# A change to a kernel

A Trainium2 kernel in Tile for eight cores. Each change is traced through the code before it is run; then its result is given, and at the end why.

## The inputs

From the reference program:

~~~python
D_MODEL = 1024
BATCH = 1
SEQ = 512
DEPTH = 1
GDN_HEADS = 8
GDN_HEAD_DIM = 128
GDN_WIDTH = GDN_HEADS * GDN_HEAD_DIM
CONV_WIDTH = 4
GDN_CHUNK = 64
FOX_HEADS = 16
FOX_HEAD_DIM = 64
FOX_WIDTH = FOX_HEADS * FOX_HEAD_DIM
FOX_BLOCK = 128
D_FF = -(-8 * D_MODEL // (3 * 256)) * 256
EPS = 1e-6
IN_SPLITS = (
    GDN_WIDTH, GDN_WIDTH, GDN_WIDTH,
    GDN_WIDTH,
    GDN_HEADS, GDN_HEADS,
    FOX_WIDTH, FOX_WIDTH, FOX_WIDTH,
    FOX_HEADS,
    FOX_WIDTH,
    D_MODEL, D_MODEL,
)
D_IN = sum(IN_SPLITS)
kernel_name = "hybrid_gdn_fox_gated_merge"
_drawn_inputs = setup_float32
def setup_float32(seed: int = 0) -> dict:
    key = jax.random.key(0)
    ks = jax.random.split(key, 20)
    f32 = jnp.float32
    def dense(k, fan_in, fan_out):
        return jax.random.normal(k, (DEPTH, fan_in, fan_out), f32) * fan_in ** -0.5
    def gain(k, n):
        return 1.0 + 0.02 * jax.random.normal(k, (DEPTH, n), f32)
    x = jax.random.normal(ks[0], (BATCH, SEQ, D_MODEL), f32)
    dt = jnp.exp(jax.random.uniform(ks[5], (DEPTH, GDN_HEADS), f32,
                                    minval=np.log(1e-3), maxval=np.log(1e-1)))
    return {
        "x": x,
        "norm_mix_w": gain(ks[1], D_MODEL),
        "w_in": dense(ks[2], D_MODEL, D_IN),
        "conv_w": jax.random.normal(ks[3], (DEPTH, CONV_WIDTH, 3 * GDN_WIDTH), f32) * CONV_WIDTH ** -0.5,
        "a_log": jnp.log(jax.random.uniform(ks[4], (DEPTH, GDN_HEADS), f32, minval=1.0, maxval=16.0)),
        "dt_bias": dt + jnp.log(-jnp.expm1(-dt)),
        "gdn_norm_w": gain(ks[6], GDN_HEAD_DIM),
        "fox_f_bias": jax.random.uniform(ks[7], (DEPTH, FOX_HEADS), f32, minval=1.0, maxval=4.0),
        "w_branch_a": dense(ks[8], GDN_WIDTH, D_MODEL),
        "w_branch_b": dense(ks[9], FOX_WIDTH, D_MODEL),
        "w_out": dense(ks[10], D_MODEL, D_MODEL),
        "norm_ffn_w": gain(ks[11], D_MODEL),
        "w_gate": dense(ks[12], D_MODEL, D_FF),
        "w_up": dense(ks[13], D_MODEL, D_FF),
        "w_down": dense(ks[14], D_FF, D_MODEL),
        "norm_final_w": 1.0 + 0.02 * jax.random.normal(ks[15], (D_MODEL,), f32),
    }
def setup_float32(seed=0):
    import zlib
    import numpy as np
    out = dict(_drawn_inputs(seed))
    spreads = {}
    factors = {'norm_mix_w': 4.354, 'gdn_norm_w': 8.0, 'norm_ffn_w': 13.378, 'norm_final_w': 8.189}
    for name, (base, spread) in spreads.items():
        noise = np.random.default_rng([zlib.crc32(name.encode()), seed]).standard_normal(out[name].shape)
        drawn = base * np.exp(spread * noise) if base else spread * noise
        out[name] = __import__('jax').numpy.asarray(drawn.astype(out[name].dtype))
    for name, factor in factors.items():
        out[name] = (out[name] * factor).astype(out[name].dtype)
    return out
def setup_inputs():
    return {k: jnp.asarray(v).astype(jnp.bfloat16) for k, v in setup_float32(0).items()}
~~~

## The kernel

This version passes the check below. Parts that the changes do not touch are left out, as marked.

~~~python
import numpy as np
import ml_dtypes
from concourse import mybir, bass
AF = mybir.ActivationFunctionType
OP = mybir.AluOpType
BF = mybir.dt.bfloat16
F32 = mybir.dt.float32
AX = ("core_a", "core_b", "hbm")
GRP = [list(range(8))]
def input_shard_spec():
    return {
        "w_gate": (None, None, AX),
        "w_up": (None, None, AX),
        "w_down": (None, AX, None),
        "a_log": (None, AX),
        "dt_bias": (None, AX),
        "fox_f_bias": (None, AX),
    }
def _consts():
    i = np.arange(128)
    ident = np.eye(128)
    triu = (i[:, None] <= i[None, :]).astype(np.float32)
# ... lines 23 to 31 left out
def kernel(tc, ins, outs):
# ... lines 33 to 36 left out
    V, A, PE, G = nc.vector, nc.scalar, nc.tensor, nc.gpsimd
# ... lines 38 to 41 left out
    def mm(o, l, r, start, stop, tr=False):
        return PE.matmul(o, l, r, start=start, stop=stop, skip_group_check=True, is_transpose=tr or None)
    def act(o, i, f, **k):
        return A.activation(o, i, f, **k)
    def table(name):
        A.preload_act_table_set(name)
    NLE, EXP = "natural_log_exp_and_others", "exp_and_others"
    ET = mybir.EngineType
    with tc.sbuf_pool(name="sb", bufs=1) as sb, tc.psum_pool(name="ps", bufs=1) as ps, \
            tc.manual_schedule(engines={ET.PE, ET.Activation, nc.vector.engine, nc.sync.engine}):
        def T(shape, dt, name, tag=None, bufs=None):
            tag = tag or SHARE.get(name)
            if tag is None:
                return sb.tile(shape, dt, name=name)
            return sb.tile(shape, dt, name=name, tag=tag, bufs=bufs or 1)
        SHARE = {}
# ... lines 58 to 68 left out
        def P(tag, shape, dt=F32):
            _n[0] += 1
            return ps.tile(shape, dt, name=f"{tag}{_n[0]}", tag=tag, bufs={"tu": 2, "w": 1, "y": 2, "x": 3}[tag])
# ... lines 72 to 95 left out
        def keep_warm(n):
            for _ in range(n):
                mm(warm[:], zero[:, 0:128], zero[:], True, True)
# ... lines 99 to 120 left out
        def load_w(name, off):
            t = T([128, 8, 128], BF, "w_" + name)
            nc.sync.dma_start(out=t[:], in_=w[:, bass.ds(pid * 128 + off, 128)].rearrange("(k p) c -> p k c", p=128))
            ws[name] = t
# ... lines 125 to 147 left out
        TRIU, SL, CM = big[:, 0, :], big[:, 1, :], big[:, 2, :]
        MASK = [big[:, 3 + i, :] for i in range(7)]
# ... lines 150 to 159 left out
        V.tensor_copy(cols[:, 0:8], pcl[:, 0:8])
        def flat(t):
            return t[:].rearrange("p a b -> p (a b)")
        def bcol(c, k, n=128):
            return c.unsqueeze(2).to_broadcast([128, k, n])
        pkh = [P("y", [128, 2, 128]) for _ in range(2)]
        def k_tile(i):
            for k in range(8):
                mm(pkh[i // 2][:, i % 2, :], ws["k"][:, k, :], xnT[i][:, k, :], i % 2 == 0 and k == 0, k == 7)
        dgs = []
        def x_scale(i):
            junk = T([128, 1024], BF, f"junk{i}")
            if i == 1:
                V.tensor_tensor_reduce(junk[:], xt[i][:], xt[i][:], 1.0, 0.0, OP.mult, OP.add, accum_out=ssx[:, i:i + 1])
            else:
                act(junk[:], xt[i][:], AF.Square, accum_out=ssx[:, i:i + 1])
            act(lnx[:, i:i + 1], ssx[:, i:i + 1], AF.Ln, scale=1.0 / 1024, bias=eps[:, 0:1])
            act(rsx[:, i:i + 1], lnx[:, i:i + 1], AF.Exp, scale=-0.5)
        def x_diag(i):
            dg = T([128, 128], BF, f"dg{i}", "dg", 2)
            V.tensor_scalar(dg[:], ident[:], rsx[:, i:i + 1], None, OP.mult)
            dgs.append(dg)
        def x_tr(i):
            pts = [P("x" if i % 2 == 0 else "tu", [128, 4, 128]) for _ in range(2)]
            for hh in range(2):
                for k in range(4):
                    mm(pts[hh][:, k, :], xt[i][:, (4 * hh + k) * 128:(4 * hh + k + 1) * 128], dgs[i][:], k == 0, True)
            return pts
        def x_ev(i, pts, hh, on_act):
            if on_act:
                for k in range(4):
                    act(xnT[i][:, 4 * hh + k, :], pts[hh][:, k, :], AF.Copy, scale=nmw[:, 4 * hh + k:4 * hh + k + 1])
            else:
                V.tensor_tensor(xnT[i][:, 4 * hh:4 * hh + 4, :], pts[hh][:], bcol(nmw[:, 4 * hh:4 * hh + 4], 4), OP.mult)
# ... lines 194 to 201 left out
        def g_tile(i):
            for k in range(8):
                mm(pg[:, i, :], xnT[i][:, k, :], w4[:, k, :], i == 0 and k == 0, k == 7)
# ... lines 205 to 230 left out
        p3 = x_tr(3)
        A.copy(pads["k"][:, 3:259], flat(pkh[0]))
        x_ev(3, p3, 0, False)
        x_ev(3, p3, 1, True)
        V.tensor_scalar(coef[:, 0:1], coef[:, 0:1], -1.0, None, OP.mult)
        pg = P("w", [128, 4, 4])
        k_tile(2)
# ... lines 238 to 243 left out
        id2 = T([128, 128], BF, "id2")
        G.tensor_scalar(id2[:], ident[:], 2.0, None, OP.mult)
        hgw = T([128, 1], F32, "hgw")
        G.tensor_scalar(hgw[:], gnw, 0.5, None, OP.mult)
        hnfw = T([128, 8], F32, "hnfw")
        G.tensor_scalar(hnfw[:], nfw, 0.5, None, OP.mult)
        fq = [T([128, 512], BF, f"fq{h}") for h in range(2)]
        G.memset(fq[0][64:128, :], 0.0)
        G.memset(fq[1][0:64, :], 0.0)
        VV = [T([128, 4, 128], BF, f"V{h}") for h in range(2)]
        G.memset(VV[0][:, :, 64:128], 0.0)
# ... lines 255 to 257 left out
        def proj_chunks(name, p, swap=False):
            for i in range(4):
                for k in range(8):
                    l, r = (xnT[i][:, k, :], ws[name][:, k, :]) if swap else (ws[name][:, k, :], xnT[i][:, k, :])
                    mm(p[:, i, :], l, r, i == 0 and k == 0, k == 7)
                if i < 3:
                    yield 0.55
# ... lines 265 to 271 left out
        nbr2 = T([128, 4], F32, "nbr2")
        rk = T([128, 4], F32, "rk")
        lt = T([128, 4, 128], BF, "lt")
        Uf = []
        q2k = {}
        def gates():
            g_tile(3)
            zt = T([128, 4, 4], F32, "zt")
            na = T([128, 4, 4], F32, "na")
            V.tensor_tensor(zt[:], pg[:], bias4[:].unsqueeze(1).to_broadcast([128, 4, 4]), OP.add)
            V.scalar_tensor_tensor(flat(na), flat(zt), -1.0, flat(zt), OP.mult, OP.min)
            act(na[:], na[:], AF.Exp)
            act(na[:], na[:], AF.Ln, bias=1.0)
            V.tensor_tensor(zt[:], zt[:], sgn[:], OP.mult)
            V.scalar_tensor_tensor(flat(zt), flat(zt), 0.0, flat(na), OP.max, OP.add)
            V.tensor_tensor(gt[:], zt[:], coef[:].unsqueeze(1).to_broadcast([128, 4, 4]), OP.mult)
            table(EXP)
            act(beta[:], gt[:, :, 1], AF.Exp)
            G.tensor_copy(ghl[:, 0, :, :], gt[:].rearrange("p n j -> p j n"))
            G.tensor_tensor(ghl[:, 1, :, :], gt[:].rearrange("p n j -> p j n"), ghl[:, 0, :, :], OP.subtract)
            V.tensor_tensor(gtri[:], TRIU.unsqueeze(1).to_broadcast([128, 4, 128]), bcol(gt[:, :, 0], 4), OP.mult)
        def gdn():
            k2 = T([128, 4, 128], BF, "c2_k")
            sqk = T([128, 4, 128], BF, "sqk")
            c2["k"] = k2
            th = T([128, 512], BF, "th_k")
            pad = pads["k"]
            V.tensor_copy(pad[:, 259:515], flat(pkh[1]))
            gates()
            pcs = []
            def kconv(h):
                pc = P("tu", [128, 2, 128])
                for j in range(4):
                    mm(flat(pc), diag[:, 4 + j, :], pad[:, 256 * h + j:256 * h + j + 256], j == 0, j == 3)
                pcs.append(pc)
            kconv(0)
            yield 0.3
# ... lines 309 to 313 left out
            for h in range(2):
                act(th[:, 256 * h:256 * h + 256], flat(pcs[h]), AF.Tanh, scale=0.5)
            act(dT[:], pd[:], AF.Exp)
            for h in range(2):
                sl = slice(256 * h, 256 * h + 256)
                V.scalar_tensor_tensor(flat(k2)[:, sl], th[:, sl], 1.0, flat(pcs[h]), OP.add, OP.mult)
                V.tensor_tensor(flat(sqk)[:, sl], flat(k2)[:, sl], flat(k2)[:, sl], OP.mult)
            pcol = P("y", [128, 5, 4])
            for i in range(2):
# ... lines 323 to 327 left out
                for s in (1, 2, 3):
                    mm(pcol[:, 3:5, s:4], ones[:], gf[:, :, 0:4 - s], False, i == 1 and s == 3)
            act(ecol[:], pcol[:, 0:3, :], AF.Exp)
            negc = T([128, 8], F32, "negc")
            act(negc[:].rearrange("p (h n) -> p h n", h=2), pcol[:, 3:5, :], AF.Copy, scale=-1.0)
            nc.sync.dma_start(out=cdram[:].rearrange("m p -> p m"), in_=negc[:], allow_slow_non_contiguous=True)
            for h in range(2):
                nc.sync.dma_start(out=cb[h][:], in_=cdram[4 * h:4 * h + 4, :].rearrange("(o m) p -> o (m p)", o=1).partition_broadcast(128))
            load_w("ma", 8224)
            load_w("mb", 9248)
            for h in range(2):
                nc.sync.dma_start(out=xm[32 * h:32 * h + 32, :], in_=x[bass.ds(pid * 32 + 256 * h, 32), :])
# ... lines 340 to 346 left out
            for f in range(3):
                n = 128 if f < 2 else 96
                nc.sync.dma_start(out=wd[0:n, f, :], in_=ins["w_down"][0][f * 128:f * 128 + n, :])
            yield 1.2
# ... lines 351 to 354 left out
            for n in range(4):
                mm(pG[:, n, :], k2[:, n, :], k2[:, n, :], n == 0, True)
            V.tensor_scalar(sk[:], pss[:], 4e-6, None, OP.add)
            V.reciprocal(r2[:], sk[:])
            V.scalar_tensor_tensor(nbr2[:], r2[:], -1.0, beta[:], OP.mult, OP.mult)
            G.tensor_tensor(rk[:], sk[:], half4[:], OP.pow)
            yield 0.6
            L = [None] + [T([128, 4, 128], BF, f"L{lv}") for lv in range(1, 7)]
            TUs = [[T([128, 4, 128], BF, f"tu{g}_{i}") for i in range(2)] for g in range(2)]
            idb = ident[:].unsqueeze(1).to_broadcast([128, 2, 128])
            for g in range(2):
# ... lines 366 to 369 left out
                V.tensor_tensor(U1, lt[:, gs, :], MASK[0].unsqueeze(1).to_broadcast([128, 2, 128]), OP.mult)
                V.tensor_tensor(U1, U1, idb, OP.add)
                for lv in (1, 2):
                    V.tensor_tensor(L[lv][:, gs, :], lt[:, gs, :], MASK[lv].unsqueeze(1).to_broadcast([128, 2, 128]), OP.mult)
# ... lines 374 to 376 left out
            TU = [P("tu", [128, 4, 128]) for _ in range(2)]
            for g in range(2):
                for c in range(2):
                    mm(TU[g][:, c, :], TUs[g][0][:, 2 + c, :], ident[:], c == 0, False)
                mm(TU[g][:, 2:4, :], ident[:], TUs[g][0][:, 2:4, :], False, False)
                (A.copy if g == 0 else V.tensor_copy)(TUs[g][0][:, 0:2, :], TU[g][:, 0:2, :])
                yield FILL
            for lv in range(1, 7):
                last = lv == 6
                Ys = [None, None]
                def ystage(g):
                    cur = TUs[g][(lv - 1) % 2]
                    pY = P("y", [128, 2, 128])
                    for c in range(2):
                        mm(pY[:, c, :], L[lv][:, 2 * g + c, :], cur[:, c, :], c == 0, True)
                    Y = T([128, 2, 128], BF, f"Y{lv}_{g}", f"Y{g}", 2)
                    (V.tensor_copy if g == 0 else A.copy)(Y[:], pY[:])
                    Ys[g] = Y
                def tstage(g):
                    cur, nxt, Y = TUs[g][(lv - 1) % 2], TUs[g][lv % 2], Ys[g]
                    for c in range(2):
                        if not last:
                            mm(TU[g][:, c, :], cur[:, 2 + c, :], Y[:, c, :], False, True)
                        mm(TU[g][:, 2 + c, :], Y[:, c, :], cur[:, 2 + c, :], False, True)
                    o = 2 if last else 0
                    (A.copy if g == 0 else V.tensor_copy)(nxt[:, o:4, :], TU[g][:, o:4, :])
                for st in (ystage, tstage):
                    for g in range(2):
                        st(g)
                        yield FILL
            Uf.extend(TUs[n // 2][0][:, 2 + n % 2, :] for n in range(4))
        FILL = 0.8
        hrinv = T([128, 4], F32, "hrinv")
        br = T([128, 4], F32, "br")
        esr = T([128, 4], F32, "esr")
        egb = T([128, 4, 128], BF, "egb")
        qe = T([128, 4, 128], BF, "qe")
        vk = T([128, 4, 2, 128], BF, "vk")
        kq = T([128, 4, 2, 128], BF, "kq")
        dTm = T([128, 4, 128], BF, "dTm")
        sq_q = T([128, 512], BF, "sq_q")
        zz = T([128, 512], BF, "zz")
        live = {}
        done = set()
        def proj(name, swap=False):
            def g():
                p = live[name] = P("x", [128, 4, 128])
                yield from proj_chunks(name, p, swap)
                yield 0.55
            return g
        def pad_ev(name):
            return lambda: A.copy(pads[name][:, 3:], flat(live[name]))
        def conv(s, name):
            def g():
                pc = live["c" + name] = P("x", [128, 512])
                for j in range(4):
                    mm(pc[:], diag[:, s * 4 + j, :], pads[name][:, j:j + 512], j == 0, j == 3)
                yield 1.05
            return g
        def conv_ev(name):
            def f():
                pc = live["c" + name]
                th = T([128, 512], BF, "th_" + name)
                act(th[:], pc[:], AF.Tanh, scale=0.5)
                o = c2[name] = T([128, 4, 128], BF, "c2_" + name)
                V.scalar_tensor_tensor(flat(o), th[:], 1.0, pc[:], OP.add, OP.mult)
            return f
        def trans(nm):
            def g():
                p = live["t" + nm] = P("w", [128, 4, 128], BF)
                for n in range(4):
                    mm(p[:, n, :], c2[nm][:, n, :], ident[:], True, True, tr=True)
                yield 0.27
            return g
        def pk_ev():
            V.scalar_tensor_tensor(hrinv[:], sk[:], 0.5, rk[:], OP.mult, OP.mult)
            V.tensor_tensor(br[:], beta[:], rk[:], OP.mult)
            V.tensor_tensor(esr[:], ecol[:, 1, :], rk[:], OP.mult)
            G.tensor_tensor(dTm[:], dT[:], TRIU.unsqueeze(1).to_broadcast([128, 4, 128]), OP.mult)
            V.tensor_tensor(vk[:, :, 1, :], live["tk"][:], bcol(ecol[:, 0, :], 4), OP.mult)
            V.tensor_tensor(kq[:, :, 0, :], live["tk"][:], bcol(esr[:], 4), OP.mult)
        def pv_ev():
            V.tensor_tensor(vk[:, :, 0, :], live["tv"][:], bcol(hrinv[:], 4), OP.mult)
            done.add("v")
        def pe():
            p = live["e"] = P("w", [128, 4, 128])
            mm(p[:], ones[:], gtri[:], True, True)
            yield 0.27
        def pe_ev():
            act(egb[:], live["e"][:], AF.Exp)
            G.tensor_tensor(qe[:], c2["q"][:], egb[:], OP.mult)
            G.tensor_tensor(sq_q[:], flat(c2["q"]), flat(c2["q"]), OP.mult)
            done.add("e")
        def pqk():
            p = live["qk"] = P("w", [128, 4, 128])
            for n in range(4):
                mm(p[:, n, :], c2["k"][:, n, :], c2["q"][:, n, :], n == 0, True)
            yield 0.27
        def pqk_ev():
            for n in range(4):
                V.scalar_tensor_tensor(kq[:, n, 1, :], live["qk"][:, n, :], rk[:, n:n + 1], dTm[:, n, :], OP.mult, OP.mult)
            done.add("qk")
        fkT = T([128, 512], BF, "fkT")
        def fk_ev():
            A.copy(fkT[:], flat(live["fk"]))
        def fq_ev():
            p = live["fq"]
            act(fq[0][0:64, :], flat(p)[0:64], AF.Copy, scale=0.125)
            act(fq[1][64:128, :], flat(p)[64:128], AF.Copy, scale=0.125)
        def fv_ev():
            p = live["fv"]
            for h in range(2):
                A.copy(VV[h][:, :, 64 * h:64 * h + 64], p[:, :, 64 * h:64 * h + 64])
        def z_ev():
            p = live["z"]
            thz = T([128, 512], BF, "thz")
            act(thz[:], flat(p), AF.Tanh, scale=0.5)
            V.scalar_tensor_tensor(zz[:], thz[:], 1.0, flat(p), OP.add, OP.mult)
            done.add("z")
        def fo_ev():
            tho = live["tho"] = T([128, 512], BF, "tho")
            act(tho[:], flat(live["fo"]), AF.Tanh, scale=0.5)
        pkb = T([128, 8, 2, 64], BF, "pkb")
        pkm = T([128, 8, 64], BF, "pkm")
        pka = T([128, 8, 64], BF, "pka")
        def ma_ev():
            act(pkb[:, :, 1, :].rearrange("p s (h f) -> p h s f", h=2), flat(live["ma"]).rearrange("p (h s f) -> p h s f", h=2, s=8), AF.Tanh, scale=0.5)
            table(NLE)
        def mb_ev():
            V.tensor_copy(pkm[:].rearrange("p s (h f) -> p h s f", h=2), flat(live["mb"]).rearrange("p (h s f) -> p h s f", h=2, s=8))
        def pipe(items):
            pend = None
            for it in items:
                g, ev = it if isinstance(it, tuple) else (it, None)
                first = True
                for c in g():
                    if first and pend:
                        pend()
                        pend = None
                    first = False
                    yield c
                pend = ev
            if pend:
                pend()
        nmx = T([128, 2, 4], F32, "nmx")
        sm = T([128, 2, 4], F32, "sm")
        rsm = T([128, 2, 4], F32, "rsm")
        PT = T([128, 2, 4, 512], BF, "PT")
        pms = {}
        def fS(n):
            W = 128 * (n + 1)
            def g():
                if W <= 256:
                    st = P("x", [128, 2, 256])
                for h in range(2):
                    s = st[:, h, :] if W <= 256 else P("x", [128, 512])[:]
                    live["s", h] = s
                    mm(s[:, 0:W], fq[h][:, n * 128:n * 128 + 128], fkT[:, 0:W], h == 0 or W > 256, False)
                    mm(s[:, n * 128:W], ident[:], CM, False, True)
                yield 0.3 + 0.135 * n
            def ev():
                for h in range(2):
                    s = live["s", h]
                    so = T([128, 512], F32, f"so{h}{n}", "so", 2)
                    V.tensor_tensor_reduce(so[:, 0:W], s[:, 0:W], cb[h][:, 0:W], -1.0, 1e30, OP.add, OP.min, accum_out=nmx[:, h, n:n + 1])
                    Pm = pms[h] = T([128, 512], BF, f"P{h}{n}", "Pm", 3)
                    act(Pm[:, 0:W], so[:, 0:W], AF.Exp, scale=-1.0, bias=nmx[:, h, n:n + 1], accum_out=sm[:, h, n:n + 1])
                for h in range(2):
                    V.reciprocal(rsm[:, h, n:n + 1], sm[:, h, n:n + 1])
                    V.tensor_scalar(pms[h][:, 0:W], pms[h][:, 0:W], rsm[:, h, n:n + 1], 0.5, OP.mult, OP.mult)
            return g, ev
        def fP(n):
            W = 128 * (n + 1)
            def g():
                pp = live["pp"] = P("w", [128, 2, 4, 128], BF)
                for h in range(2):
                    for m in range(n + 1):
                        mm(pp[:, h, m, :], pms[h][:, m * 128:m * 128 + 128], ident[:], True, True, tr=True)
                yield 0.14 * (n + 1)
            def ev():
                A.copy(PT[:, :, 0:n + 1, n * 128:n * 128 + 128], live["pp"][:, :, 0:n + 1, :])
            return g, ev
        def fV(half):
            q0 = 256 * half
            def g():
                pob = live["pob", half] = P("x", [128, 256])
                todo = [(h, m) for m in range(2 * half + 2) for h in range(2)]
                for i, (h, m) in enumerate(todo):
                    lo = max(q0, 128 * m)
                    mm(pob[:, lo - q0:256], VV[h][:, m, :], PT[:, h, m, lo:q0 + 256], i == 0, i == len(todo) - 1)
                yield 0.4 + 0.4 * half
            def ev():
                V.scalar_tensor_tensor(pkb[:, :, 0, 32 * half:32 * half + 32], live["tho"][:, q0:q0 + 256].rearrange("p (s f) -> p s f", s=8), 1.0,
                                       live["pob", half][:].rearrange("p (s f) -> p s f", s=8), OP.add, OP.mult)
            return g, ev
        uw = T([128, 4, 2, 128], BF, "uw")
        at = T([128, 4, 128], BF, "at")
        ct = T([128, 4, 128], BF, "ct")
        S = [None] + [T([128, 128], BF, f"S{i}") for i in (1, 2, 3)]
        oa = [pka[:, :, 32 * h:32 * h + 32] for h in range(2)]
        def gdn_uw(half):
            yield from gate("v")
            n0 = 2 * half
            for c in range(2):
                pu = P("tu", [128, 2, 128])
                mm(pu[:], Uf[n0 + c], vk[:, n0 + c, :, :], True, True)
                if c == 0:
                    V.tensor_scalar(uw[:, n0, :, :], pu[:], br[:, n0:n0 + 1], None, OP.mult)
                else:
                    act(uw[:, n0 + 1, :, :], pu[:], AF.Copy, scale=br[:, n0 + 1:n0 + 2])
            yield 0.3
        def gate(*names):
            while not all(n in done for n in names):
                yield 0.5
        tails = {}
        def gdn_tail_a():
            yield from gate("e", "qk", "z")
            pS = P("tu", [128, 3, 128])
            pac = P("tu", [128, 2, 2, 128])
            poa = [P("w", [128, 2, 128]), P("y", [128, 2, 128])]
            pac3 = P("y", [128, 128])
            for n in (1, 2):
                mm(pac[:, n - 1, :, :], uw[:, n, 1, :], kq[:, n, :, :], n == 1, True)
            mm(pac3[:], uw[:, 3, 1, :], kq[:, 3, 1, :], True, True)
            for n in range(3):
                mm(pS[:, n, :], kq[:, n, 0, :], uw[:, n, 0, :], n == 0, n == 0)
            for n in (1, 2):
                V.scalar_tensor_tensor(at[:, n, :], ident[:], ecol[:, 2, n:n + 1], pac[:, n - 1, 0, :], OP.mult, OP.subtract)
                if n == 1:
                    A.copy(S[1][:], pS[:, 0, :])
            for n in (1, 2):
                V.tensor_tensor(ct[:, n, :], qe[:, n, :], pac[:, n - 1, 1, :], OP.subtract)
            V.tensor_tensor(ct[:, 3, :], qe[:, 3, :], pac3[:], OP.subtract)
            for n in range(4):
                mm(poa[n // 2][:, n % 2, :], uw[:, n, 0, :], kq[:, n, 1, :], n % 2 == 0, n == 0)
            yield 0.5
            sq_o = [T([128, 256], BF, f"sq_o{h}") for h in range(2)]
            og = [T([128, 256], BF, f"og{h}") for h in range(2)]
            def out(h):
                lo = 256 * h
                act(sq_o[h][:], flat(poa[h]), AF.Square)
                V.scalar_tensor_tensor(og[h][:], flat(poa[h]), hgw[:], zz[:, lo:lo + 256], OP.mult, OP.mult)
                tails[h] = sq_o[h], og[h]
            for n in (1, 2):
                mm(pS[:, n, :], at[:, n, :], S[n][:], False, True)
                A.copy(S[n + 1][:], pS[:, n, :])
                mm(poa[n // 2][:, n % 2, :], S[n][:], ct[:, n, :], False, True)
                if n == 1:
                    out(0)
                yield 0.5
            mm(poa[1][:, 1, :], S[3][:], ct[:, 3, :], False, True)
            out(1)
            yield 0.5
        def gdn_tail_b():
            rso = [T([128, 256], F32, f"rso{h}") for h in range(2)]
            rsb = [T([128, 256], BF, f"rsb{h}") for h in range(2)]
            for half in range(2):
                lo = 256 * half
                prs = P("x", [128, 256])
                mm(prs[:], cqq[:], sq_q[:, lo:lo + 256], True, False)
                mm(prs[:], ones128[:], tails[half][0][:], False, True)
                act(rso[half][:], prs[:], AF.Ln, bias=eps[:, 1:2])
            for half in range(2):
                act(rsb[half][:], rso[half][:], AF.Exp, scale=-0.5)
                V.tensor_tensor(oa[half], tails[half][1][:].rearrange("p (s f) -> p s f", s=8), rsb[half][:].rearrange("p (s f) -> p s f", s=8), OP.mult)
        def drain(*gens):
            gens = list(gens)
            while gens:
                for g in list(gens):
                    try:
                        next(g)
                    except StopIteration:
                        gens.remove(g)
        def seq(*gens):
            for g in gens:
                yield from g
        def par(*gens):
            gens = list(gens)
            while gens:
                for g in list(gens):
                    try:
                        yield next(g)
                    except StopIteration:
                        gens.remove(g)
        def weave(main, fill):
            t = 0.0
            for dt_ in main:
                t += dt_
                while t > 0:
                    c = next(fill, None)
                    if c is None:
                        t = 0.0
                        break
                    t -= c
# ... lines 671 to 673 left out
        HT = [[T([128, 8, 128], BF, f"HT{h}{b}") for b in range(2)] for h in range(2)]
        rb = [T([128, 8, 32], F32, f"rb{h}") for h in range(2)]
        h1 = [T([128, 8, 32], BF, f"h1{h}") for h in range(2)]
        def bcast(cc, i, dst, src, kind):
            kw = {"rearrange": "R p S f -> S p R f"} if kind == "a2a" else {"repeat": "R p f -> S p R f"}
            inc = cc.remote_dma_broadcast_einops(dst, src, remote_sem=cc.sems[i], **kw)
            cc.wait_inc(cc.sems[i], inc, acquire=[dst])
        def ymm(p, W_, r, start):
            for mt in range(8):
                for k in range(8):
                    mm(p[:, mt, :], W_[:, k, mt * 128:mt * 128 + 128], r(k), start and mt == 0 and k == 0, k == 7)
                if mt % 2:
                    yield 0.4
        def yphase(cc):
            pyb = P("x", [128, 8, 64])
            eg = T([128, 8, 64], BF, "eg")
            table(EXP)
            act(eg[:], em[:], AF.Tanh, scale=0.5)
            table(NLE)
            p0 = [P("y", [128, 4, 32]) for _ in range(2)]
            p1 = P("x", [128, 8, 32])
            php = [lambda mt: p0[mt // 4][:, mt % 4, :], lambda mt: p1[:, mt, :]]
            for h in range(2):
                for mt in range(8):
                    mm(php[h](mt), xm[:, mt * 128:mt * 128 + 128], id2[:, 32 * h:32 * h + 32], mt == 0 or h == 0 and mt == 4, False)
            yield from ymm(pyb, wb, lambda k: eb[:, k, 0, :], True)
            yb2 = T([128, 8, 64], BF, "yb2")
            V.scalar_tensor_tensor(yb2[:], eg[:], 1.0, pyb[:], OP.add, OP.mult)
            pya = [P("tu", [128, 4, 64]) for _ in range(2)]
            ya2 = T([128, 8, 64], BF, "ya2")
            y2 = T([128, 8, 64], BF, "y2")
            for b in range(2):
                for m in range(4):
                    for k in range(8):
                        mm(pya[b][:, m, :], wa[:, k, (4 * b + m) * 128:(4 * b + m + 1) * 128], ea[:, k, :], m == 0 and k == 0, k == 7)
                kb = slice(4 * b, 4 * b + 4)
                V.scalar_tensor_tensor(ya2[:, kb, :], eb[:, kb, 1, :], 1.0, pya[b][:], OP.add, OP.mult)
                V.tensor_tensor(y2[:, kb, :], ya2[:, kb, :], yb2[:, kb, :], OP.add)
                yield 1.1
            h1w = [T([128, 8, 32], BF, f"h1w{h}") for h in range(2)]
            sqh = [T([128, 8, 32], BF, f"sqh{h}") for h in range(2)]
            rh = [T([128, 32], F32, f"rh{h}") for h in range(2)]
            def stats(h):
                prh = P(("w", "x")[h], [128, 32])
                for mt in range(8):
                    mm(prh[:], ones1k[:], sqh[h][:, mt, :], mt == 0, mt == 7)
                act(rh[h][:], prh[:], AF.Ln, bias=eps[:, 0:1])
                act(rh[h][:], rh[h][:], AF.Exp, scale=-0.5)
                bcast(cc, 5 + 3 * h, rb[h][:], rh[h][:], "ag")
            def wo_mm(h, b, mts):
                for mt in mts:
                    for k in range(4 * b, 4 * b + 4):
                        mm(php[h](mt), wo[:, k, mt * 128:mt * 128 + 128], y2[:, k, 32 * h:32 * h + 32], False, k == 7)
            wo_mm(0, 0, range(8))
            for g in range(2):
# ... lines 729 to 731 left out
                bcast(cc, 3 + g, HT[0][g][:], h1w[0][:, ks, :].rearrange("p k t -> p (k t)"), "ag")
                act(sqh[0][:, ks, :], p0[g][:], AF.Square, scale=0.5)
                act(h1[0][:, ks, :], p0[g][:], AF.Copy, scale=0.5)
            wo_mm(1, 0, range(8))
            stats(0)
            wo_mm(1, 1, range(8))
            V.tensor_tensor(h1w[1][:], p1[:], bcol(hnfw[:], 8, 32), OP.mult)
            for g in range(2):
                bcast(cc, 6 + g, HT[1][g][:], h1w[1][:, 4 * g:4 * g + 4, :].rearrange("p k t -> p (k t)"), "ag")
            act(sqh[1][:], p1[:], AF.Square, scale=0.5)
            act(h1[1][:], p1[:], AF.Copy, scale=0.5)
            yield 0.1
            stats(1)
        def keep_warm_y(n):
            wt = P("x", [128, 512])
            for _ in range(n):
                mm(wt[:], zero[:, 0:128], zero[:], True, True)
        aT = {}
        def ffn_f(half, f):
            pg = P("y", [128, 256])
            pu = P("tu", [128, 256])
            rbf = flat(rb[half])
            for p, W_ in ((pg, wg), (pu, wu)):
                for k in range(8):
# ... lines 756 to 758 left out
                if p is pg:
# ... lines 760 to 763 left out
                    V.tensor_tensor(g[:], pg[:], rbf, OP.mult)
                    act(tg[:], g[:], AF.Tanh, scale=0.5)
                    g2 = T([128, 256], BF, f"g2{half}{f}", "g2", 2)
                    V.tensor_tensor(g2[:], g[:], rbf, OP.mult)
                    V.scalar_tensor_tensor(gr[:], tg[:], 1.0, g2[:], OP.add, OP.mult)
                    yield 0.5
            af = T([128, 256], BF, f"a{half}{f}")
# ... lines 771 to 777 left out
        def down1(cc, s0):
            for tp in range(2):
                dn = T([128, 8, 8, 16], BF, f"dn1{tp}")
                p = [P("x", [128, 4, 128]) for _ in range(2)]
                def part(b, fs):
                    for f in fs:
                        r = aT[1, f][:].rearrange("p (s t) -> p s t", s=8)[:, :, 16 * tp:16 * tp + 16]
                        for m in range(4):
                            mt = 4 * b + m
                            mm(p[b][:, m, :], wd[:, f, mt * 128:mt * 128 + 128], r, f == 0 and m == 0, f == 2)
                def evac(b):
                    o = dn[:, :, 4 * b:4 * b + 4, :].rearrange("p s m t -> p m s t")
                    i = p[b][:].rearrange("p m (s t) -> p m s t", s=8)
                    if b == 0:
                        V.tensor_scalar(o, i, 0.5, None, OP.mult)
                    else:
                        act(o, i, AF.Copy, scale=0.5)
                part(0, (0, 1))
                part(1, (0, 1))
# ... lines 797 to 802 left out
        def down(half, cc, s0):
            for j in range(2):
                dn = T([128, 8, 4, 32], BF, f"dn{half}{j}")
                for qq in range(2):
                    p = P("x", [128, 2, 256])
                    for f in range(3):
                        for c in range(2):
                            mt = 2 * (2 * qq + c) + j
                            mm(p[:, c, :], wd[:, f, mt * 128:mt * 128 + 128], aT[half, f][:], f == 0 and c == 0, f == 2)
                    o = dn[:, :, 2 * qq:2 * qq + 2, :].rearrange("p s q t -> p q s t")
                    i = p[:].rearrange("p q (s t) -> p q s t", s=8)
                    if qq == 0:
                        V.tensor_scalar(o, i, 0.5, None, OP.mult)
                    else:
                        act(o, i, AF.Copy, scale=0.5)
                    yield 0.8
                bcast(cc, s0 + j, rd[half][j][:], dn[:].rearrange("p s q t -> p s (q t)"), "a2a")
        nlb = nlw.rearrange("p (q j) -> p j q", j=2)
        def gather0(cc, s0, fw):
            pf = P("x", [128, 2, 128], BF)
            for j in range(2):
                mm(pf[:, j, :], fw[:, j, :, :].rearrange("p t q -> p (t q)"), ident[:], True, True, tr=True)
            fo_ = T([128, 2, 128], BF, "fo_0")
            V.tensor_copy(fo_[:], pf[:])
            bcast(cc, s0, fall[0], flat(fo_), "ag")
        def final0(cc, s0):
            a4 = T([128, 4, 128], F32, "a4")
# ... lines 830 to 832 left out
            h1j = h1[0][:].rearrange("p (q j) f -> p j q f", j=2)
            G.tensor_tensor(a4[:], rd[0][0][:, 0:4, :], rd[0][0][:, 4:8, :], OP.add)
            G.tensor_tensor(a4[:, 0:2, :], a4[:, 0:2, :], a4[:, 2:4, :], OP.add)
            G.tensor_tensor(rs[:].rearrange("p q t -> p (q t)"), a4[:, 0, :], a4[:, 1, :], OP.add)
            G.tensor_tensor(rs[:], rs[:], h1j[:, 0, :, :], OP.add)
            G.tensor_tensor(fw1[:, 0, :, :], rs[:], bcol(nlb[:, 0, :], 4, 32), OP.mult)
            yield 1.0
# ... lines 840 to 852 left out
            rf = T([128, 32], F32, "rf0")
            act(rf[:], prf[:], AF.Ln, bias=eps[:, 0:1])
            act(rf[:], rf[:], AF.Exp, scale=-0.5)
            fw = T([128, 2, 32, 4], BF, "fw0")
            for j in range(2):
# ... lines 858 to 861 left out
        def final1(cc, s0):
            sc = {}
            def red(tp):
                fn = P(("w", "y")[tp], [128, 8, 16])
                mm(fn[:], ident[:], h1[1][:, :, 16 * tp:16 * tp + 16], True, False)
                for R in range(8):
                    mm(fn[:], ident[:], rd[1][tp][:, R, :], False, R == 7)
                sqf = T([128, 8, 16], BF, f"sqf1{tp}")
                act(sqf[:], fn[:], AF.Square)
                fw1 = T([128, 8, 16], F32, f"fw11{tp}")
                V.tensor_tensor(fw1[:], fn[:], bcol(nlw, 8, 16), OP.mult)
                sc[tp] = sqf, fw1
            def norm(tp):
                sqf, fw1 = sc[tp]
                prf = P("tu", [128, 16])
                for mt in range(8):
                    mm(prf[:], ones1k[:], sqf[:, mt, :], mt == 0, mt == 7)
                rf = T([128, 16], F32, f"rf1{tp}")
                act(rf[:], prf[:], AF.Ln, bias=eps[:, 0:1])
                act(rf[:], rf[:], AF.Exp, scale=-0.5)
                fw = T([128, 2, 16, 4], BF, f"fw1{tp}")
                V.tensor_tensor(fw[:].rearrange("p j t q -> p q j t"), fw1[:].rearrange("p (q j) t -> p q j t", j=2),
                                rf[:].unsqueeze(1).unsqueeze(1).to_broadcast([128, 4, 2, 16]), OP.mult)
                sc[tp] = fw
            def emit(tp):
                pf = P("x", [64, 2, 128], BF)
                for j in range(2):
                    mm(pf[:, j, :], sc[tp][:, j, :, :].rearrange("p t q -> p (t q)"), ident[:], True, True, tr=True)
                fo_ = T([64, 2, 128], BF, f"fo_1{tp}")
                V.tensor_copy(fo_[:], pf[:])
                bcast(cc, s0 + tp, fall[1][tp], flat(fo_), "ag")
            red(0)
            norm(0)
            red(1)
            emit(0)
            norm(1)
            emit(1)
            scr = T([1, 1], BF, "scr")
            nc.sync.dma_start(out=scr[:], in_=rd[1][1][0:1, 7, 0:1])
            o0 = out[0:256, :].rearrange("(r t) (q f) -> (t q) r f", t=32, q=4)
            o = out[256:512, :].rearrange("(r u t) (q f) -> u (t q) r f", u=2, t=16, q=4)
            nc.sync.dma_start(out=o0[:, 0:4, :], in_=fall[0][:, 0:4, :])
            nc.sync.dma_start(out=o[0], in_=fall[1][0])
            nc.sync.dma_start(out=o0[:, 4:8, :], in_=fall[0][:, 4:8, :])
            nc.sync.dma_start(out=o[1], in_=fall[1][1])
        k_tile(3)
        fill = pipe([(proj("fk"), fk_ev), (proj("v"), pad_ev("v")), (trans("k"), pk_ev), (proj("q"), pad_ev("q")), (conv(2, "v"), conv_ev("v")),
                     (proj("fq"), fq_ev), (conv(0, "q"), conv_ev("q")), fS(0), (proj("z"), z_ev), (trans("v"), pv_ev), fS(1), fP(0),
                     (proj("fo"), fo_ev), (pe, pe_ev), fS(2), fP(1), (proj("ma"), ma_ev), (pqk, pqk_ev), fS(3), fP(2),
                     (proj("fv", True), fv_ev)])
        weave(gdn(), fill)
        drain(fill)
        fill = pipe([fP(3), fV(0), fV(1), (proj("mb"), mb_ev)])
        weave(seq(gdn_uw(0), gdn_uw(1), gdn_tail_a()), fill)
        drain(fill)
        with tc.collective(replica_groups=GRP, sems=9,
                           shared_outs=[eb[:].rearrange("p a b c -> p a (b c)"), em[:], ea[:], ] + [t[:] for t in HT[0] + HT[1] + rb]) as cc:
            bcast(cc, 0, eb[:].rearrange("p a b c -> p a (b c)"), pkb[:].rearrange("p a b c -> p a (b c)"), "a2a")
            bcast(cc, 1, em[:], pkm[:], "a2a")
            gdn_tail_b()
            bcast(cc, 2, ea[:], pka[:], "a2a")
            yp = yphase(cc)
            for t in yp:
                if t == 0.1:
                    break
            f00 = ffn_f(0, 0)
            next(f00)
            next(f00)
            drain(yp)
        table(EXP)
        with tc.collective(replica_groups=GRP, sems=7,
                           shared_outs=[t[:] for t in rd[0] + rd[1]] + [fall[0]] + fall[1]) as cc:
            drain(seq(f00, ffn_f(0, 1), ffn_f(0, 2)))
            f10 = ffn_f(1, 0)
            weave(down(0, cc, 0), f10)
            fl = final0(cc, 4)
            next(fl)
            drain(seq(f10, ffn_f(1, 1)))
            f12 = ffn_f(1, 2)
            next(f12)
            next(fl)
            next(f12)
            next(f12)
            next(fl)
            drain(f12)
            table(NLE)
            d1 = down1(cc, 2)
            next(d1)
            next(d1)
            next(fl)
            drain(d1)
            drain(fl)
            final1(cc, 5)
~~~

## The check

Each version is built for the chip and then run in the instruction-level simulator with its race detector on. The run must end, and the outputs must be finite and agree with the reference within bounds. A version can fail by a data race, a semaphore race, a deadlock, NaN or inf, wrong values, a read of memory that it has not written, or a refusal by the build. The simulator fills memory that was never written with NaN and refuses most reads of bytes that still belong to an earlier tile. Tile gives a tile its slot at its first write; tiles of one tag take their slots in the order in which the code first writes them, while other ready work may be reordered; a deadlock over slots is found when the kernel is built.

## Change 1, to the kernel above

~~~diff
--- before.py
+++ after.py
@@ -434,13 +434,13 @@
                 yield 1.05
             return g
         def conv_ev(name):
-            def f():
-                pc = live["c" + name]
-                th = T([128, 512], BF, "th_" + name)
-                act(th[:], pc[:], AF.Tanh, scale=0.5)
+            th = T([128, 512], BF, "th_" + name)
+            def s1():
+                act(th[:], live["c" + name][:], AF.Tanh, scale=0.5)
+            def s2():
                 o = c2[name] = T([128, 4, 128], BF, "c2_" + name)
-                V.scalar_tensor_tensor(flat(o), th[:], 1.0, pc[:], OP.add, OP.mult)
-            return f
+                V.scalar_tensor_tensor(flat(o), th[:], 1.0, live["c" + name][:], OP.add, OP.mult)
+            return s1, s2
         def trans(nm):
             def g():
                 p = live["t" + nm] = P("w", [128, 4, 128], BF)
@@ -454,6 +454,7 @@
             V.tensor_tensor(esr[:], ecol[:, 1, :], rk[:], OP.mult)
             G.tensor_tensor(dTm[:], dT[:], TRIU.unsqueeze(1).to_broadcast([128, 4, 128]), OP.mult)
             V.tensor_tensor(vk[:, :, 1, :], live["tk"][:], bcol(ecol[:, 0, :], 4), OP.mult)
+        def pk_ev2():
             V.tensor_tensor(kq[:, :, 0, :], live["tk"][:], bcol(esr[:], 4), OP.mult)
         def pv_ev():
             V.tensor_tensor(vk[:, :, 0, :], live["tv"][:], bcol(hrinv[:], 4), OP.mult)
@@ -472,10 +473,13 @@
             for n in range(4):
                 mm(p[:, n, :], c2["k"][:, n, :], c2["q"][:, n, :], n == 0, True)
             yield 0.27
-        def pqk_ev():
-            for n in range(4):
-                V.scalar_tensor_tensor(kq[:, n, 1, :], live["qk"][:, n, :], rk[:, n:n + 1], dTm[:, n, :], OP.mult, OP.mult)
-            done.add("qk")
+        def pqk_ev(ns):
+            def f():
+                for n in ns:
+                    V.scalar_tensor_tensor(kq[:, n, 1, :], live["qk"][:, n, :], rk[:, n:n + 1], dTm[:, n, :], OP.mult, OP.mult)
+                if 3 in ns:
+                    done.add("qk")
+            return f
         fkT = T([128, 512], BF, "fkT")
         def fk_ev():
             A.copy(fkT[:], flat(live["fk"]))
@@ -488,10 +492,10 @@
             for h in range(2):
                 A.copy(VV[h][:, :, 64 * h:64 * h + 64], p[:, :, 64 * h:64 * h + 64])
         def z_ev():
-            p = live["z"]
-            thz = T([128, 512], BF, "thz")
-            act(thz[:], flat(p), AF.Tanh, scale=0.5)
-            V.scalar_tensor_tensor(zz[:], thz[:], 1.0, flat(p), OP.add, OP.mult)
+            live["thz"] = T([128, 512], BF, "thz")
+            act(live["thz"][:], flat(live["z"]), AF.Tanh, scale=0.5)
+        def z_ev2():
+            V.scalar_tensor_tensor(zz[:], live["thz"][:], 1.0, flat(live["z"]), OP.add, OP.mult)
             done.add("z")
         def fo_ev():
             tho = live["tho"] = T([128, 512], BF, "tho")
@@ -505,19 +509,21 @@
         def mb_ev():
             V.tensor_copy(pkm[:].rearrange("p s (h f) -> p h s f", h=2), flat(live["mb"]).rearrange("p (h s f) -> p h s f", h=2, s=8))
         def pipe(items):
-            pend = None
+            pend = []
             for it in items:
-                g, ev = it if isinstance(it, tuple) else (it, None)
-                first = True
+                g, *evs = it
                 for c in g():
-                    if first and pend:
-                        pend()
-                        pend = None
-                    first = False
+                    for e in list(pend):
+                        e.pop(0)()
+                        if not e:
+                            pend.remove(e)
                     yield c
-                pend = ev
-            if pend:
-                pend()
+                pend.append(evs)
+            while pend:
+                for e in list(pend):
+                    e.pop(0)()
+                    if not e:
+                        pend.remove(e)
         nmx = T([128, 2, 4], F32, "nmx")
         sm = T([128, 2, 4], F32, "sm")
         rsm = T([128, 2, 4], F32, "rsm")
@@ -534,28 +540,36 @@
                     mm(s[:, 0:W], fq[h][:, n * 128:n * 128 + 128], fkT[:, 0:W], h == 0 or W > 256, False)
                     mm(s[:, n * 128:W], ident[:], CM, False, True)
                 yield 0.3 + 0.135 * n
-            def ev():
+            sos = {}
+            def s1():
                 for h in range(2):
                     s = live["s", h]
-                    so = T([128, 512], F32, f"so{h}{n}", "so", 2)
+                    so = sos[h] = T([128, 512], F32, f"so{h}{n}", "so", 2)
                     V.tensor_tensor_reduce(so[:, 0:W], s[:, 0:W], cb[h][:, 0:W], -1.0, 1e30, OP.add, OP.min, accum_out=nmx[:, h, n:n + 1])
+            def s2():
+                for h in range(2):
                     Pm = pms[h] = T([128, 512], BF, f"P{h}{n}", "Pm", 3)
-                    act(Pm[:, 0:W], so[:, 0:W], AF.Exp, scale=-1.0, bias=nmx[:, h, n:n + 1], accum_out=sm[:, h, n:n + 1])
+                    act(Pm[:, 0:W], sos[h][:, 0:W], AF.Exp, scale=-1.0, bias=nmx[:, h, n:n + 1], accum_out=sm[:, h, n:n + 1])
+            def s3():
                 for h in range(2):
                     V.reciprocal(rsm[:, h, n:n + 1], sm[:, h, n:n + 1])
                     V.tensor_scalar(pms[h][:, 0:W], pms[h][:, 0:W], rsm[:, h, n:n + 1], 0.5, OP.mult, OP.mult)
-            return g, ev
+                done.add(("P", n))
+            return g, s1, s2, s3
         def fP(n):
             W = 128 * (n + 1)
             def g():
+                assert ("P", n) in done
                 pp = live["pp"] = P("w", [128, 2, 4, 128], BF)
                 for h in range(2):
                     for m in range(n + 1):
                         mm(pp[:, h, m, :], pms[h][:, m * 128:m * 128 + 128], ident[:], True, True, tr=True)
                 yield 0.14 * (n + 1)
+            def cp(h):
+                A.copy(PT[:, h, 0:n + 1, n * 128:n * 128 + 128], live["pp"][:, h, 0:n + 1, :])
             def ev():
                 A.copy(PT[:, :, 0:n + 1, n * 128:n * 128 + 128], live["pp"][:, :, 0:n + 1, :])
-            return g, ev
+            return (g, ev) if n < 3 else (g, lambda: cp(0), lambda: cp(1))
         def fV(half):
             q0 = 256 * half
             def g():
@@ -905,13 +919,13 @@
             nc.sync.dma_start(out=o0[:, 4:8, :], in_=fall[0][:, 4:8, :])
             nc.sync.dma_start(out=o[1], in_=fall[1][1])
         k_tile(3)
-        fill = pipe([(proj("fk"), fk_ev), (proj("v"), pad_ev("v")), (trans("k"), pk_ev), (proj("q"), pad_ev("q")), (conv(2, "v"), conv_ev("v")),
-                     (proj("fq"), fq_ev), (conv(0, "q"), conv_ev("q")), fS(0), (proj("z"), z_ev), (trans("v"), pv_ev), fS(1), fP(0),
-                     (proj("fo"), fo_ev), (pe, pe_ev), fS(2), fP(1), (proj("ma"), ma_ev), (pqk, pqk_ev), fS(3), fP(2),
-                     (proj("fv", True), fv_ev)])
+        fill = pipe([(proj("fk"), fk_ev), (proj("v"), pad_ev("v")), (trans("k"), pk_ev, pk_ev2), (proj("q"), pad_ev("q")), (conv(2, "v"), *conv_ev("v")),
+                     (proj("fq"), fq_ev), (conv(0, "q"), *conv_ev("q")), fS(0), (proj("z"), z_ev, z_ev2), (trans("v"), pv_ev), fS(1), fP(0),
+                     (proj("fo"), fo_ev), (pe, pe_ev), fS(2), fP(1), (proj("ma"), ma_ev), (pqk, pqk_ev((0, 1)), pqk_ev((2, 3))), fS(3), fP(2),
+                     (proj("fv", True), fv_ev), fP(3)])
         weave(gdn(), fill)
         drain(fill)
-        fill = pipe([fP(3), fV(0), fV(1), (proj("mb"), mb_ev)])
+        fill = pipe([fV(0), fV(1), (proj("mb"), mb_ev)])
         weave(seq(gdn_uw(0), gdn_uw(1), gdn_tail_a()), fill)
         drain(fill)
         with tc.collective(replica_groups=GRP, sems=9,
~~~

### Trace

1. The diff, hunk by hunk.
- `conv_ev` splits into `s1` (Tanh into `th`) and `s2` (`c2[name]`). `th` is now created when the item list is built. Both read the "x" bank `live["c"+name]`.
- `pk_ev` hands its last line, `kq[:, :, 0, :]` from `live["tk"]` ("w"), to `pk_ev2`.
- `pqk_ev(ns)` makes two stages over n in (0,1) and (2,3), reading `live["qk"]` ("w").
- `z_ev` splits, with `thz` kept in `live`.
- `pipe` holds a list of stage lists and pops one stage of each at every yield.
- `fS` has three stages (tags "x", "so", "Pm"). `fP` gains an assert, and for n = 3 two copies.
- The item list takes stars and tuples, and `fP(3)` moves to the end of the first fill.

2. Python mechanics of `pipe`. `g, *evs = it` makes `evs` a list. Every item is a tuple with at least one stage, so `e.pop(0)` never meets an empty list. Could `pend.remove(e)` remove the wrong entry? The emptied `e` equals `[]`, and any other emptied list has already been removed, so the first equal entry is `e`. The closing `while pend` runs the leftovers. `fV` and `fP` return tuples that unpack, so this closes.

3. First trips. `proj` yields four times, `trans`, `conv` and `fS` once.
- fk: nothing pending. v: y1 runs `fk_ev`. trans k: `pad_ev("v")`.
- proj q: y1 `pk_ev`, y2 `pk_ev2`. conv v: `pad_ev("q")`.
- proj fq: y1 `s1` of v, y2 `s2` of v. conv q: `fq_ev`.
Conv v reads `pads["v"]` after its copy was emitted, and conv q reads `pads["q"]` after its own. `esr`, read in `pk_ev2`, is written in `pk_ev` on the same in-order list.

4. Middle trips.
- fS(0): `s1` of q. proj z: y1 `s2` of q and fS0 `s1`, y2 fS0 `s2`, y3 fS0 `s3`.
- trans v: `z_ev`; it reads `c2["v"]`, set at fq y2. fS(1): `z_ev2`, `pv_ev`.
- fP(0): fS1 `s1`; ("P",0) was set at z y3, so the assert holds.
- proj fo: y1 fS1 `s2` and fP0 copy, y2 fS1 `s3`. pe: `fo_ev`. fS(2): `pe_ev`.
- fP(1): fS2 `s1`; ("P",1) was set at fo y2.
- proj ma: y1 fS2 `s2` and fP1 copy, y2 fS2 `s3`.
`pe_ev` and `pqk` need `c2["q"]`, which exists since z y1.

5. Last trips.
- pqk: `ma_ev`. fS(3): `pqk` stage (0,1).
- fP(2): its transposes are emitted, then stage (2,3) and fS3 `s1`. ("P",2) was set at ma y2.
- proj fv: y1 fS3 `s2` and fP2 copy, y2 fS3 `s3`.
- fP(3): `fv_ev`; ("P",3) was set at fv y2. After the end: `cp(0)`, `cp(1)`.
All four asserts hold.

6. Do the shared dictionaries still name the right tile? `pms[h]` is replaced by fS1 `s2` at fo y1, after fP0's matmuls; by fS2 `s2` at ma y1, after fP1's; by fS3 `s2` at fv y1, after fP2's. Between an fS's `s2` and `s3` no other fS runs `s2`. `live["s", h]` is read by `s1` before the next fS emits: fS0 at z, fS1 at fP0, fS2 at fP1. `live["pp"]` is copied before the next fP: fo y1, ma y1, fv y1. The names stay right.

7. SBUF rings. "so" has two slots: fS(n+1) `s1` needs the two tiles read by fS(n) `s2`, already emitted. "Pm" has three: fS1 `s2` takes the third slot, then that of P0's first tile, freed by the fP0 transposes emitted earlier. On ScalarE the Exp of h = 1 therefore waits for fP0's matmuls, and the fP0 copy follows it. Does fP0 need anything behind that Exp? It reads only the earlier `pms` and a "w" slot freed by `pv_ev`, so there is no cycle. The same holds for n = 2 and 3, subject to step 9 for fP2's slot.

8. The "x" ring, three slots. Around conv q the live tiles are fq, cq, fS0; z takes fq's slot, whose `fq_ev` was emitted at conv q. fS1 needs cq or fS0, both last read at z y1. fS2 needs two, with fo read at pe and fS1 at fP0. fS3 needs two: fS2's pair was read at fP1 and ma at pqk. fv needs one, with ma's free. Every release precedes its claimant.

9. The "w" ring has one slot. In order: tk (last read q y2), tv (fS1), pp0 (fo y1), e (fS2), pp1 (ma y1), qk, pp2, pp3. The pair qk to pp2 differs: pp2's first transpose is emitted before stage (2,3), which still reads `live["qk"]`. Does this overwrite qk, or hang? The slot is given at pp2's first write, and the release of qk depends on all its accessors, stage (2,3) included. PE therefore waits for VectorE at that point. Stage (2,3) needs the qk matmuls, `rk` and `dTm`, all emitted earlier. VectorE's work in front of it, gdn's included, was emitted before fP2's matmuls, since matmuls and stage come in the same `next(fill)`. None of that work depends on fP2 or later PE work. The wait is one-way: a PE stall, not a cycle, and the read sees qk still owning the bank. The Trainium skill, on its PSUM page, says two engines in one bank and quadrant at once collide; the release keeps PE's write behind VectorE's read.

10. `fP(3)` in the first fill. pp3 claims "w" after the fP2 copy, emitted at fv y1. It is [128, 2, 4, 128] bf16, 2048 bytes per partition, one bank. `cp(0)` and `cp(1)` cover h = 0 and 1, m = 0 to 3, columns 384 to 511, exactly the former region. `weave(gdn(), fill)` or at the latest `drain(fill)` emits them before `fV(0)`. fV reads block (m, n) only for n ≥ m, each written by its fP. `poa[0]` in `gdn_tail_a` takes "w" after both copies.

11. Activation tables. `ma_ev` ends with `table(NLE)` at pqk. Every Tanh of this fill precedes it: conv v at fq y1, conv q at fS0, z at trans v, fo at pe, and `ma_ev`'s own at pqk. Exp for fS3 comes after it and belongs to that set by its name; the Trainium skill's ScalarE page lists exp and ln together there. No Tanh lands behind the switch.

12. Operands and gates. The instructions are the old ones in pieces; VectorE takes one PSUM tensor each time, and the halved copies are bf16 reads into SBUF. `done.add("qk")` fires only for (2, 3), after all four n, and "z" after `zz`. `th` created early gets its slot only at its first write. `SHARE`'s contents are left out, so any tag for `th_v` or `thz` cannot be judged; the printed write order of those tiles is unchanged.

13. gdn's partly unseen lines keep their place, because the yields of the first items keep number and value. The second fill is shorter by one item, and `weave` handles exhaustion through `next(fill, None)`.

14. Weighing. No printed line yields a wrong tile, a stale read or a cycle. The riskiest new access is stage (2,3) reading qk behind pp2's first write in code order. It closes on the release that counts every accessor and on fP2 and that stage being emitted in one step with nothing needed from later PE work. The forecast is a pass, with remaining doubt at that slot.

Verdict before the run: it passes the check (chance of passing: 80 in 100).

### Result

The version passed the check.

## Why change 1 passed

A near version deadlocked:

~~~text
concourse.bass_interp.DeadlockException: Deadlock detected!
Tile w66_1147 (needed by I-1162, InstMatmult from kernel.py::43) is waiting for a slot of tag 'w' of pool 'ps' (bufs=1); all of that tag's slots are held by w60_1124.
If the tiles on a line above must be live at the same time, raise bufs= for their tag or give some of them another tag.
Core 0, ins I-1163, InstMatmult from kernel.py::43 deadlocked waiting for instruction I-1162, InstMatmult from kernel.py::43 to start in instruction I-1163
Core 0, ins I-1164, InstMatmult from kernel.py::43 deadlocked waiting for instruction I-1163, InstMatmult from kernel.py::43 to start in instruction I-1164
[cut]
~~~

From that version to this one:

~~~diff
--- before.py
+++ after.py
@@ -923,8 +923,8 @@
                      (proj("fq"), fq_ev), (conv(0, "q"), *conv_ev("q")), fS(0), (proj("z"), z_ev, z_ev2), (trans("v"), pv_ev), fS(1), fP(0),
                      (proj("fo"), fo_ev), (pe, pe_ev), fS(2), fP(1), (proj("ma"), ma_ev), (pqk, pqk_ev((0, 1)), pqk_ev((2, 3))), fS(3), fP(2),
-                     (proj("fv", True), fv_ev)])
+                     (proj("fv", True), fv_ev), fP(3)])
         weave(gdn(), fill)
         drain(fill)
-        fill = pipe([fP(3), fV(0), fV(1), (proj("mb"), mb_ev)])
+        fill = pipe([fV(0), fV(1), (proj("mb"), mb_ev)])
         weave(seq(gdn_uw(0), gdn_uw(1), gdn_tail_a()), fill)
         drain(fill)
~~~

It holds because `fP(3)` now closes the first fill. Both `cp(0)` and `cp(1)` are therefore emitted, by `drain(fill)` at the latest, before `fV(0)`, `fV(1)` and `gdn_tail_a` emit anything.

The two copies are the tight spot, since `pipe` emits one stage of each pending item per yield. In the near version `fP(3)` opened the second fill. Running `weave` by hand: `gdn_uw(0)` adds 0.3 and `fP(3)` costs 0.56. `gdn_uw(1)` brings t to 0.04, so `fV(0)` is emitted with `cp(0)`. At t = -0.36 `gdn_tail_a` emits its first part, including `poa`'s matmuls. Only then does `fV(1)` emit its matmuls, and `cp(1)` after them.

Counting `P` calls from w60 as `fP(3)`'s tile gives tu61, tu62, x63, tu64, tu65, so w66 is `poa[0]`. This fits the message, which does not name the tiles' owners. w66 waits for w60's release, which needs `cp(1)`. `cp(1)` writes columns of `PT` that `fV(1)` reads earlier in the code, so it waits for those matmuls. They stand behind `poa` on the manually scheduled PE list. That last link is likely: the printed message is cut.

The rule, from the message and the code: a one-slot tag is freed only after its last reader, and, where PE is manually scheduled, that reader must not need PE work behind the claimant. Before the change one `ev` copied both halves ahead of `fV(1)`.

On a chip. No chip run of this version is shown, and a pass in the simulator leaves that open.

The trace in hindsight. Step 10 decided it: the order in "`drain(fill)` emits them before `fV(0)`" and in "`poa[0]` in `gdn_tail_a` takes "w" after both copies" is what the near version breaks. Its recount holds: 2 × 4 × 128 × 2 = 2048 bytes, columns 384 to 511.

Step 14 ranked the qk to pp2 claim in step 9 as riskiest; the near fault was the same kind of claim two claims later on that tag, pp3 to `poa[0]`, and the trace did not ask what order the split copies would have had in the second fill. The pass settles step 9's stall as no cycle in the build. Steps 9 and 13 rested partly on left-out gdn lines, and step 12 on the unseen `SHARE`; the result shows no harm there in the simulator.

To carry over. When an evacuation is split into stages that a software pipeline emits one per yield, check that the last stage is still emitted before the matmuls that read its output, and that, where it is emitted after the next claimant of its one-slot tag (as with qk and pp2 here), it needs no PE work behind that claimant on the manually scheduled PE list, walking the weave budget by hand.
